# A change to a kernel

A Trainium2 kernel in Tile. Each change is traced through the code before it is run; then its result is given, and at the end why.

## The inputs

From the reference program:

~~~python
D_MODEL = 1024
BATCH = 1
SEQ = 256
DEPTH = 2
RWKV_HEADS = 8
RWKV_HEAD_DIM = 64
RWKV_WIDTH = RWKV_HEADS * RWKV_HEAD_DIM
DECAY_LORA = 64
AAA_LORA = 64
GATE_LORA = 128
RWKV_GN_EPS = 64e-5
RWKV_COLS = 3 * RWKV_WIDTH + DECAY_LORA + AAA_LORA + GATE_LORA
CONF_WIDTH = 256
CONF_CONV_WIDTH = 31
CONF_COLS = 2 * CONF_WIDTH
SHORT_WIDTH = 256
SHORT_CONV_WIDTH = 3
SHORT_COLS = 3 * SHORT_WIDTH
N_BRANCHES = 3
GATE_COLS = N_BRANCHES * D_MODEL
IN_COLS = RWKV_COLS + CONF_COLS + SHORT_COLS + GATE_COLS
D_FF = 2816
N_EXPERTS = 8
TOP_K = 2
EXPERT_FF = 2816
MOE_BLOCK = 256
LN_EPS = 1e-5
kernel_name = "hybrid_rwkv7_conformer_shortconv_moe_deepnorm"
~~~

The reference program's inputs, by name, type and shape:

~~~text
x: float32 [1, 256, 1024]
w_in: float32 [2, 1024, 6144]
rwkv_mu: float32 [2, 1792]
rwkv_w0: float32 [2, 512]
rwkv_w2: float32 [2, 64, 512]
rwkv_a0: float32 [2, 512]
rwkv_a2: float32 [2, 64, 512]
rwkv_g2: float32 [2, 128, 512]
rwkv_k_k: float32 [2, 512]
rwkv_k_a: float32 [2, 512]
rwkv_r_k: float32 [2, 8, 64]
rwkv_ln_g: float32 [2, 512]
rwkv_ln_b: float32 [2, 512]
rwkv_w_o: float32 [2, 512, 1024]
conf_dw: float32 [2, 31, 256]
conf_dw_b: float32 [2, 256]
conf_ln_g: float32 [2, 256]
conf_ln_b: float32 [2, 256]
conf_w_o: float32 [2, 256, 1024]
short_dw: float32 [2, 3, 256]
short_w_o: float32 [2, 256, 1024]
w_out: float32 [2, 1024, 1024]
ln1_g: float32 [2, 1024]
ln1_b: float32 [2, 1024]
ffn_w_gate: float32 [1, 1024, 2816]
ffn_w_up: float32 [1, 1024, 2816]
ffn_w_down: float32 [1, 2816, 1024]
moe_router: float32 [1, 1024, 8]
moe_w_gate: float32 [1, 8, 1024, 2816]
moe_w_up: float32 [1, 8, 1024, 2816]
moe_w_down: float32 [1, 8, 2816, 1024]
ln2_g: float32 [2, 1024]
ln2_b: float32 [2, 1024]
~~~

## The kernel

This version passes the check below. Parts that the changes do not touch are left out, as marked.

~~~python
import math
from contextlib import ExitStack
import numpy as np
import concourse.bass as bass
import concourse.bacc as bacc
import concourse.tile as tile
from concourse import mybir
from concourse.bass_utils import run_bass_kernel_spmd
F32 = mybir.dt.float32
F32R = mybir.dt.float32r
U32 = mybir.dt.uint32
I32 = mybir.dt.int32
AF = mybir.ActivationFunctionType
OP = mybir.AluOpType
AX = mybir.AxisListType
PSUM = bass.MemoryType.PSUM
D = 1024
T = 256
DEPTH = 2
NH = 8
CH = 4
FF = 2816
NE = 8
NJ = FF // 256
ALPHA = (2.0 * DEPTH) ** 0.25
LN_EPS = 1e-5
GN_EPS = 64e-5
EDEC = math.exp(-0.5)
R0, K0, V0, WA, PG, CF, SH, GT0 = 0, 4, 8, 12, 13, 14, 18, 24
PROJ_A = [(WA, PG), (K0, K0 + 1), (K0 + 2, K0 + 3), (R0, R0 + 1), (R0 + 2, R0 + 3),
          (V0, V0 + 1), (V0 + 2, V0 + 3)]
PROJ_B = [(CF, CF + 2), (CF + 1, CF + 3)]
PROJ_C = [(SH + 2, SH + 4), (SH + 3, SH + 5), (SH, SH + 1)]
PROJ_G = [(GT0 + 8 + n, GT0 + 16 + n) for n in range(8)]
PROJ_GA = [(GT0 + 2 * n, GT0 + 2 * n + 1) for n in range(4)]
RING, HL = 3, 3
CUT = (360,)
R2 = (2, 6), (3, 6)
STEPS = 1, 1, 1, 15
BIG = 4
LIMITS = 128, 64
LAG = 2
SPLITS = 3, 4, 3, 2, 3
PAR = {}
# ... lines 45 to 49 left out
NPAR = _n
# ... lines 51 to 54 left out
    def proj(w, pairs):
        for a, b in pairs:
            u = np.stack([w[:, c * 128:(c + 1) * 128].reshape(8, 128, 128) for c in (a, b)])
            units.append(u.transpose(2, 0, 1, 3).reshape(128, 2048))
    def outs(w, kt):
        n = 16 // kt
        u = w.reshape(kt, 128, 8 // n, n, 128).transpose(2, 1, 3, 0, 4)
        for g in range(8 // n):
            units.append(u[g].reshape(128, 2048))
    def rows(w):
        k = w.shape[0] // 256
        u = w.reshape(k, 2, 128, 1024).transpose(0, 2, 1, 3)
        for g in range(k):
            units.append(u[g].reshape(128, 2048))
# ... lines 69 to 99 left out
    def cm(a):
        return a.reshape(-1, 128).T
# ... lines 102 to 119 left out
class Net:
    A_TAGS = ("a", "Pi", "QR", "XV", "r", "k", "kk", "v", "RH")
    def __init__(self, ctx, tc, A, out, dbg=None, stop=None):
# ... lines 123 to 126 left out
        self.cst = ctx.enter_context(tc.tile_pool(name="cst", bufs=1))
        self.act = ctx.enter_context(tc.tile_pool(name="act", bufs=1))
        self.ring = ctx.enter_context(tc.tile_pool(name="ring", bufs=RING))
        self.hl = ctx.enter_context(tc.tile_pool(name="hl", bufs=HL))
        self.psA = ctx.enter_context(tc.tile_pool(name="psA", bufs=3, space=PSUM))
        self.psB = ctx.enter_context(tc.tile_pool(name="psB", bufs=5, space=PSUM))
# ... lines 133 to 137 left out
    def dump(self, name, ap):
        if name in self.dbg:
            self.nc.sync.dma_start(self.dbg[name], ap)
    def pa(self):
        return self.psA.tile([128, 512], F32, name="pa")
    def pb(self):
        return self.psB.tile([128, 512], F32, name="pb")
    def fetch(self, src=None):
# ... lines 146 to 149 left out
        raw = pool.tile([128, 2048], F32, name=name)
# ... lines 151 to 159 left out
    def pick(self, pools, i):
        i %= sum(n for _, n in pools)
        for p, n in pools:
            if i < n:
                return p
            i -= n
    def split(self, src):
        pool = self.pick(self.hls, self.nhl)
        self.nhl += 1
        with ExitStack() as es:
            for n, ins in self.gates:
                if self.nhl > n:
                    es.enter_context(self.tc.issue_after(ins.ins))
            hi = pool.tile([128, 1024], F32R, name="hi")
            self.nc.scalar.copy(hi, src)
            lo = pool.tile([128, 1024], F32R, name="lo")
            self.nc.vector.tensor_sub(lo, src, hi)
        return hi, lo
    def halves(self):
        raw = self.fetch()
        for h in range(2):
            yield self.split(raw[:, h * 1024:(h + 1) * 1024])
    def mm3(self, out, lh, ll, rh, rl, start, stop):
        mm = self.nc.tensor.matmul
        mm(out, lhsT=lh, rhs=rh, start=start, stop=False)
        mm(out, lhsT=lh, rhs=rl, start=False, stop=False)
        mm(out, lhsT=ll, rhs=rh, start=False, stop=stop)
    def after(self, n, ins):
        self.gates.append((self.nhl + n, ins))
    def hold(self, m, dve, act, n):
        if m:
            self.after(n, dve)
            self.after(n, act[1])
    def stt(self, out, a, s, b, op0=OP.mult, op1=OP.add):
        return self.nc.vector.scalar_tensor_tensor(out, a, s, b, op0=op0, op1=op1)
    def hilo(self, pool, src, shape, name, bufs=None):
        hi = pool.tile(shape, F32R, name=name + "h", bufs=bufs)
        lo = pool.tile(shape, F32R, name=name + "l", bufs=bufs)
        self.nc.scalar.copy(hi, src)
        self.nc.vector.tensor_sub(lo, src, hi)
        return hi, lo
    def constants(self):
        with self.tc.tile_pool(name="tmpc", bufs=1, side="right") as tp:
            self.constants_(tp)
    def constants_(self, tp):
        nc, cst, A = self.nc, self.cst, self.A
        jp = tp.tile([128, 128], I32, name="jp")
        nc.gpsimd.iota(jp, pattern=[[1, 128]], base=0, channel_multiplier=-1)
        self.ident = cst.tile([128, 128], F32, name="ident")
        nc.vector.tensor_scalar(self.ident, jp, 0.0, None, op0=OP.is_equal)
        self.upper = cst.tile([128, 128], F32, name="upper")
        nc.vector.tensor_scalar(self.upper, jp, 0.0, None, op0=OP.is_ge)
        ti = tp.tile([128, 128], I32, name="ti")
        nc.gpsimd.iota(ti, pattern=[[0, 2], [1, 64]], base=0, channel_multiplier=0)
        si = tp.tile([128, 1], I32, name="si")
        nc.gpsimd.iota(si, pattern=[[0, 1]], base=0, channel_multiplier=1)
        tf = tp.tile([128, 128], F32, name="tf")
        nc.vector.tensor_copy(tf, ti)
        pf = tp.tile([128, 1], F32, name="pf")
        nc.vector.tensor_copy(pf, si)
        half = tp.tile([128, 1], F32, name="half")
        nc.vector.tensor_scalar(half, pf, 64.0, None, op0=OP.is_ge)
        sf = tp.tile([128, 1], F32, name="sf")
        self.stt(sf, half, -64.0, pf)
        mask = self.mc.tile([128, 128], F32, name="mask")
# ... lines 225 to 227 left out
        sb = tp.tile([128, 1], F32, name="sb")
        ci = tp.tile([128, 1], I32, name="ci")
# ... lines 230 to 232 left out
        tb = tp.tile([128, 64], F32, name="tb")
        tbi = tp.tile([128, 64], I32, name="tbi")
        nc.gpsimd.iota(tbi, pattern=[[1, 4], [0, 16]], base=0, channel_multiplier=0)
        nc.vector.tensor_copy(tb, tbi)
        m1 = self.mc.tile([128, 64], F32, name="m1")
        m2 = self.mc.tile([128, 64], F32, name="m2")
        s2 = tp.tile([128, 1], F32, name="s2")
        t2 = tp.tile([128, 64], F32, name="t2")
# ... lines 241 to 246 left out
        self.od = self.mc.tile([128, 1], F32, name="od")
        nc.vector.tensor_single_scalar(ci, si, 1, op=OP.bitwise_and)
        nc.vector.tensor_copy(self.od, ci)
        self.ev = self.mc.tile([128, 1], F32, name="ev")
        nc.vector.tensor_scalar(self.ev, self.od, -1.0, 1.0, op0=OP.mult, op1=OP.add)
        self.nev = self.mc.tile([128, 1], F32, name="nev")
        nc.vector.tensor_scalar(self.nev, self.ev, -1.0, None, op0=OP.mult)
        eyei = tp.tile([128, 256], I32, name="eyei")
        nc.gpsimd.iota(eyei, pattern=[[1, 16], [-1, 16]], base=0, channel_multiplier=0)
        self.eye = self.mc.tile([128, 16, 16], F32, name="eye")
        nc.vector.tensor_scalar(self.eye.rearrange("p a b -> p (a b)"), eyei, 0.0, None, op0=OP.is_equal)
        self.bd = self.mc.tile([128, 128], F32, name="bd")
# ... lines 259 to 261 left out
        self.bdm = self.mc.tile([128, 128], F32, name="bdm")
        nc.vector.tensor_scalar(self.bdm, self.bd, 1.0 / 64.0, None, op0=OP.mult)
        self.hs = self.mc.tile([128, 4, 8], F32, name="hs")
# ... lines 265 to 268 left out
        self.hsm = self.mc.tile([128, 4, 8], F32, name="hsm")
        nc.vector.tensor_scalar(self.hsm, self.hs, 1.0 / 64.0, None, op0=OP.mult)
        pt = self.pb()
        self.hsT = self.mc.tile([8, 4, 128], F32, name="hsT")
# ... lines 273 to 275 left out
        self.onc = self.mc.tile([128, 128], F32, name="onc")
        nc.vector.memset(self.onc, 1.0 / 256.0)
        self.rst = self.mc.tile([128, 256], F32, name="rst")
        nc.vector.memset(self.rst, 1.0)
        nc.vector.memset(self.rst.rearrange("p (c t) -> p c t", t=64)[:, :, 0:1], 0.0)
        self.Sbd = [self.mc.tile([128, 4, 2, 64], F32, name=f"Sbd{i}") for i in range(2)]
        for t in self.Sbd:
            nc.vector.memset(t, 0.0)
        self.eps = cst.tile([128, 2], F32, name="eps")
        nc.vector.memset(self.eps[:, 0:1], LN_EPS)
        nc.vector.memset(self.eps[:, 1:2], GN_EPS)
    def params(self):
        nc = self.nc
        self.par = self.mc.tile([128, DEPTH, NPAR], F32, name="par")
        nc.gpsimd.dma_start(self.par, self.A["par"])
        self.omu = self.mc.tile([128, DEPTH, 18], F32, name="omu")
        nc.vector.tensor_scalar(self.omu[:, :, 0:14], self.par[:, :, 0:14], -1.0, 1.0, op0=OP.mult, op1=OP.add)
        ka = PAR["k_a"][0]
        nc.vector.tensor_scalar(self.omu[:, :, 14:18], self.par[:, :, ka:ka + 4], -1.0, 1.0, op0=OP.mult, op1=OP.add)
    def p(self, l, name, i):
        c = PAR[name][0] + i
        return self.par[:, l, c:c + 1]
    def start(self):
        nc, A = self.nc, self.A
        raw = self.ring.tile([128, 2048], F32, name="raw")
        w = A["wst"][0]
        self.unit = 1
        with self.tc.tile_pool(name="xin", bufs=1) as xp:
            xf = xp.tile([128, 8, T], F32, name="xf")
# ... lines 305 to 309 left out
            self.xTh = self.act.tile([128, 8, T], F32R, name="xTh")
            self.xTl = self.act.tile([128, 8, T], F32R, name="xTl")
# ... lines 312 to 316 left out
    def proj(self, region, hl):
        hi, lo = hl
        for k in range(8):
            s = slice(k * 128, (k + 1) * 128)
            self.mm3(region, hi[:, s], lo[:, s], self.xTh[:, k], self.xTl[:, k], k == 0, k == 7)
    def proj2(self):
        ps = self.pa()
        first, self.first = self.first, None
        for c, hl in enumerate(first or self.halves()):
            self.proj(ps[:, c * 256:(c + 1) * 256], hl)
        return ps
    def proj2_steps(self):
        ps = self.pa()
        for c, hl in enumerate(self.halves()):
            self.proj(ps[:, c * 256:(c + 1) * 256], hl)
            yield
        return ps
    def mixer(self, l):
        nc, tc = self.nc, self.tc
        other = self.fill(l)
        def step(n=1):
            for _ in range(n):
                next(other, None)
        W, WA_ = self.rwb, self.rw
        def t4(name, dt=F32, bufs=None):
            return (WA_ if name in self.A_TAGS else W).tile([128, 4, T], dt, name=name, bufs=bufs)
        dst = {"r": t4("r"), "k": t4("k"), "v": t4("v")}
        wa = W.tile([128, T], F32, name="Ls")
        pg = W.tile([128, T], F32, name="Tm")
        def shifted(ps, ct):
            t = W.tile([128, T], F32, name="sh", bufs=2)
            nc.gpsimd.memset(t[:, 0:1], 0.0)
            nc.scalar.activation(t[:, 1:T], ps[:, 0:T - 1], AF.Copy, scale=self.p(l, "mu", ct))
            o = wa if ct == WA else pg if ct == PG else dst["rkv"[ct // 4]][:, ct % 4, :]
            self.stt(o, ps, self.omu[:, l, ct:ct + 1], t)
        a = t4("a")
        P = W.tile([128, 16, 65], F32, name="P")
# ... lines 354 to 388 left out
        for pair in PROJ_A:
            ps = self.proj2()
            if pair[0] == WA:
                lora = self.ring.tile([128, 2048], F32, name="raw")[:, 0:1024]
# ... lines 393 to 405 left out
        kk = t4("kk")
# ... lines 407 to 410 left out
        ps = self.pb()
        for i in range(4):
            nc.tensor.matmul(ps[0:8, 0:T], lhsT=self.hs[:, i], rhs=sq[:, i], start=i == 0, stop=i == 3)
        d2 = W.tile([8, T], F32, name="d2")
        nc.vector.tensor_scalar(d2, ps[0:8, 0:T], 1e-24, None, op0=OP.max)
        nc.vector.reciprocal(d2, d2)
        QR = WA_.tile([128, 4, CH, 2, 64], F32, name="QR")
        BK = [W.tile([128, 4, 2, 64], F32, name="BK", bufs=5) for _ in range(CH)]
        c4 = "p a (c t) -> p a c t"
        Pv = P.rearrange("p (a c) t -> p a c t", c=CH)
        for i in range(4):
            t = W.tile([128, T], F32, name="sh", bufs=2)
# ... lines 423 to 442 left out
        PC = W.tile([128, 4, CH], F32, name="PC")
# ... lines 444 to 447 left out
        XV = WA_.tile([128, CH, NH, 64], F32, name="XV")
# ... lines 449 to 465 left out
        M = W.tile([128, 2, 2, NH, 128], F32, name="M")
# ... lines 467 to 476 left out
        for c in range(CH):
# ... lines 478 to 480 left out
            BKt.append(W.tile([128, NH, 64], F32, name="BK", bufs=5))
# ... lines 482 to 484 left out
        y = WA_.tile([128, 16, 32], F32, name="kk")
# ... lines 486 to 490 left out
        Ls = W.tile([128, 16, 16], F32, name="Ls")
        self.stt(Ls, y[:, :, 0:16], self.nev, y[:, :, 16:32], OP.mult, OP.subtract)
        Tm = W.tile([128, 16, 16], F32, name="Tm")
        nc.vector.tensor_copy(Tm, self.eye)
        tmp = W.tile([128, 256], F32, name="tmpT")
# ... lines 496 to 500 left out
        TT = WA_.tile([128, 16, 64], F32, name="r")
        TN = WA_.tile([128, 16, 64], F32, name="k")
        nc.gpsimd.memset(TT, 0.0)
        nc.gpsimd.memset(TN, 0.0)
        for dstT, view in ((TT, "p t s -> p t s"), (TN, "p t s -> p s t")):
            E = WA_.tile([128, 16, 2, 16], F32, name="RH")
# ... lines 507 to 514 left out
        LT = []
        for n, m in (("a", self.m1), ("Pi", self.m2)):
            Lt = WA_.tile([128, 16, 64], F32, name=n)
# ... lines 518 to 522 left out
        def behind(n):
            with tc.issue_after(last[-1].ins):
                step(n)
        def sysmm(lhsT, rhs):
            out = []
            for b in range(2):
                ps = self.pb()
                for s in (slice(0, 64), slice(64, 128)):
                    for n in range(8):
                        ins = nc.tensor.matmul(ps[s, n * 64:(n + 1) * 64], lhsT=lhsT[s, 8 * b + n],
                                               rhs=rhs[s, 8 * b + n], start=True, stop=True)
                out.append(ps.rearrange("p (n t) -> p n t", n=8))
            last.append(ins)
            return out
        U = W.tile([128, 16, 64], F32, name="tmp", bufs=2)
        for b, ps in enumerate(sysmm(LT[0], TN)):
# ... lines 539 to 548 left out
        U = W.tile([128, 16, 64], F32, name="tmp", bufs=2)
        for b, ps in enumerate(sysmm(LT[1], TN)):
# ... lines 551 to 558 left out
        O = t4("P")
        S = None
        for c in range(CH):
# ... lines 562 to 573 left out
            RH = WA_.tile([128, NH, 64], F32, name="RH")
# ... lines 575 to 610 left out
            S = Sn
# ... lines 612 to 622 left out
        ps = self.pb()
        for i in range(4):
            nc.tensor.matmul(ps[0:8, 0:T], lhsT=self.hsm[:, i], rhs=sq[:, i], start=i == 0, stop=i == 3)
        rs = W.tile([8, T], F32, name="d2")
# ... lines 627 to 646 left out
    def x_old(self, l):
        self.xo = []
        for m, n in enumerate(("r", "k")):
            t = self.rw.tile([128, D], F32, name=n)
            self.nc.gpsimd.dma_start(t, (self.A["xtok"] if l == 0 else self.xsave)[m])
            self.xo.append(t)
    def fill(self, l):
        nc, tc = self.nc, self.tc
        self.ybc = self.act.tile([128, 8, T], F32, name="ybc")
        yc = self.act.tile([128, 8, T], F32, name="ga")
        with tc.tile_pool(name="fl", bufs=1) as W:
            u = W.tile([128, 2, T + 30], F32, name="u")
            nc.gpsimd.memset(u[:, :, 0:30], 0.0)
            for i, pair in enumerate(PROJ_B):
                ps = yield from self.proj2_steps()
                sg = W.tile([128, T], F32, name="sg", bufs=2)
                nc.scalar.activation(sg, ps[:, T:2 * T], AF.Sigmoid)
                nc.vector.tensor_mul(u[:, i, 30:], ps[:, 0:T], sg)
            z = W.tile([128, 2, T + 2], F32, name="z")
            nc.gpsimd.memset(z[:, :, 0:2], 0.0)
            sy = W.tile([128, 2, T], F32, name="sy")
            for i, pair in enumerate(PROJ_C):
                ps = yield from self.proj2_steps()
                if i < 2:
                    sg = W.tile([128, T], F32, name="sg", bufs=2)
# ... lines 672 to 683 left out
            cv = W.tile([128, 2, T], F32, name="cv")
# ... lines 685 to 693 left out
            sq = W.tile([128, 2, T], F32, name="sy")
# ... lines 695 to 700 left out
            rs = W.tile([128, T], F32, name="sg", bufs=2)
# ... lines 702 to 724 left out
        self.ga = self.act.tile([128, 8, T], F32, name="ga")
# ... lines 726 to 728 left out
    def merge(self, l):
        nc = self.nc
        mh = self.rw.tile([128, 8, T], F32R, name="QR")
        ml = self.rw.tile([128, 8, T], F32R, name="XV")
        for g in range(2):
            raw = self.fetch()
            for hn in range(2):
# ... lines 736 to 744 left out
                t = self.rw.tile([128, 2, T], F32, name="RH")
# ... lines 746 to 749 left out
        self.acc = [self.pb() for _ in range(4)]
# ... lines 751 to 758 left out
    def out_mm(self, lh, ll, hl, m, k, last, ns=(0, 1)):
        for n in ns:
            s = slice(n * 512, (n + 1) * 512)
            self.mm3(self.acc[2 * m + n], lh, ll, hl[0][:, s], hl[1][:, s], k == 0, k == last)
    def ln_rows(self, idx, pool, names=("lnG", "lnB")):
        G = pool.tile([128, D], F32, name=names[0])
        B = pool.tile([128, D], F32, name=names[1])
        self.row_load(G, idx, 0)
        self.row_load(B, idx, 1)
        return G, B
    def row_load(self, t, idx, j):
        row = self.A["lnp"][idx, j]
        self.nc.gpsimd.dma_start(t, bass.AP(tensor=row.tensor, offset=row.offset, ap=[[0, 128], [1, D]]))
    def norm(self, m, src, G, B, out=None):
# ... lines 773 to 775 left out
        st = cst.tile([128, 2, 6], F32, name="st", bufs=2)
# ... lines 777 to 781 left out
        mv = cst.tile([128, 2], F32, name="mv", bufs=2)
        nc.vector.bn_aggr(mv, st)
        rs = cst.tile([128, 1], F32, name="rs", bufs=2)
# ... lines 785 to 793 left out
    def to_T(self, m, dst=None):
        nc = self.nc
        if dst is None:
            if m == 0:
                self.xTh = self.act.tile([128, 8, T], F32R, name="xTh")
                self.xTl = self.act.tile([128, 8, T], F32R, name="xTl")
            c = slice(m * 128, (m + 1) * 128)
            dst = self.xTh[:, :, c], self.xTl[:, :, c]
        ins = []
# ... lines 803 to 815 left out
    def ffn(self, l, W):
        nc = self.nc
        self.acc = None
        def down(m, j, hh, hl2, wd, ns=(0, 1)):
            for f in range(2):
                s = slice(m * 128, (m + 1) * 128)
                self.out_mm(hh[:, f, s], hl2[:, f, s], wd[f], m, 2 * j + f, 2 * NJ - 1, ns)
        todo = []
        for j in range(NJ):
            hh = W.tile([128, 2, T], F32R, name="hh", bufs=3)
            hl2 = W.tile([128, 2, T], F32R, name="hl2", bufs=3)
            for f in range(2):
                ps = self.proj2()
                sg = W.tile([128, T], F32, name="fs", bufs=2)
# ... lines 830 to 845 left out
    def route_consts(self):
        nc, C = self.nc, self.cst
        self.rt = C.tile([128, 8, NE], F32, name="rt")
        nc.gpsimd.dma_start(self.rt, self.A["router"])
        it = C.tile([128, 128], I32, name="it")
        nc.gpsimd.iota(it, pattern=[[1, 128]], base=0, channel_multiplier=0)
        self.io8 = C.tile([128, NE], F32, name="io8")
        nc.vector.tensor_copy(self.io8, it[:, 0:NE])
        self.slot = C.tile([128, 128], F32, name="slot")
        nc.vector.tensor_scalar(self.slot, it, 1.0, None, op0=OP.add)
        self.ones = C.tile([128, 128], F32, name="ones")
        nc.vector.memset(self.ones, 1.0)
        self.identr = C.tile([128, 128], F32R, name="identr")
        nc.vector.tensor_copy(self.identr, self.ident)
        self.slot2 = C.tile([128, 128], F32, name="slot2")
        nc.vector.tensor_copy(self.slot2[:, 0:64], self.slot[:, 0:64])
        nc.vector.tensor_copy(self.slot2[:, 64:128], self.slot[:, 0:64])
        self.fold = C.tile([128, 64], F32, name="fold")
        nc.vector.tensor_add(self.fold, self.ident[:, 0:64], self.ident[:, 64:128])
        self.tie = C.tile([128, NE], F32, name="tie")
        nc.vector.tensor_scalar(self.tie, self.io8, -1.0, float(NE - 1), op0=OP.mult, op1=OP.add)
        nc.vector.memset(self.tie[:, 0:1], 8192.0)
        self.posr = C.tile([128, 2, NE], F32, name="posr")
        self.wtr = C.tile([128, 2, NE], F32, name="wtr")
        self.sel = C.tile([128, 2, NE], F32, name="sel")
        self.pos = C.tile([128, 2, NE], F32, name="pos")
        self.wt = C.tile([128, 2, NE], F32, name="wt")
        self.top = C.tile([128, 2, 8], F32, name="top")
        self.oh8 = C.tile([128, 2, 2, NE], F32, name="oh8")
        self.lg = C.tile([128, 2, NE], F32, name="lg")
        self.xkh = self.xkl = None
    def route_mm(self, m, xT):
        ps = self.psr = self.pa()
        for k in range(8):
            ins = self.nc.tensor.matmul(ps[:, 0:NE], lhsT=xT[:, k], rhs=self.rt[:, k], start=k == 0, stop=k == 7)
        return ins
    def route(self, m):
        nc, C, ps = self.nc, self.cst, self.psr
        nc.vector.tensor_copy(self.lg[:, m], ps[:, 0:NE])
        nc.vector.max(self.top[:, m], self.lg[:, m])
        idx = C.tile([128, 8], U32, name="idx", bufs=2)
        nc.vector.max_index(idx, self.top[:, m], self.lg[:, m])
        xf = C.tile([128, 2], F32, name="idxf", bufs=2)
        nc.vector.tensor_copy(xf, idx[:, 0:2])
        for j in range(2):
            nc.vector.tensor_scalar(self.oh8[:, m, j], self.io8, xf[:, j:j + 1], None, op0=OP.is_equal)
        nc.vector.tensor_add(self.sel[:, m], self.oh8[:, m, 0], self.oh8[:, m, 1])
    def places(self):
        nc = self.nc
        for m in range(2):
            ps = self.pa()
            if m:
                nc.tensor.matmul(ps[:, 0:NE], lhsT=self.ones, rhs=self.sel[:, 0], start=True, stop=False)
            nc.tensor.matmul(ps[:, 0:NE], lhsT=self.upper, rhs=self.sel[:, m], start=m == 0, stop=True)
            nc.vector.tensor_mul(self.pos[:, m], ps[:, 0:NE], self.sel[:, m])
    def weights(self, W):
        nc, C = self.nc, self.cst
        ps = self.pb()
        for m in range(2):
            nc.tensor.matmul(ps[:, 0:NE], lhsT=self.ones, rhs=self.sel[:, m], start=m == 0, stop=m == 1)
        cnt = C.tile([128, NE], F32, name="cnt")
        nc.vector.tensor_copy(cnt, ps[:, 0:NE])
        self.rank(cnt, W)
        ex = C.tile([128, 2, 2], F32, name="ex")
# ... lines 910 to 912 left out
        den = C.tile([128, 2], F32, name="den")
# ... lines 914 to 922 left out
    def rank(self, cnt, W):
        nc, C = self.nc, self.cst
        tmp = W.tile([128, 256], F32, name="fs", bufs=2)
        key = C.tile([128, NE], F32, name="key")
# ... lines 927 to 930 left out
        rk = C.tile([128, NE], F32, name="rk")
        nc.vector.tensor_reduce(rk, sq, axis=AX.X, op=OP.add)
        self.perm = C.tile([128, NE, NE], F32, name="perm")
# ... lines 934 to 936 left out
        of = C.tile([128, NE], F32, name="of")
        nc.vector.tensor_reduce(of, sq, axis=AX.X, op=OP.add)
        self.order = C.tile([128, NE], I32, name="order")
        nc.vector.tensor_copy(self.order, of)
        self.permute(self.posr, self.pos, W)
        self.cap = C.tile([128, NE], F32, name="cap")
        nc.vector.tensor_scalar(self.cap, rk, float(BIG), float(LIMITS[0] - LIMITS[1]), op0=OP.is_lt, op1=OP.mult)
        nc.vector.tensor_scalar(self.cap, self.cap, float(LIMITS[1]), None, op0=OP.add)
        over = C.tile([128, NE], F32, name="over")
        nc.vector.tensor_sub(over, cnt, self.cap)
        most = C.tile([128, 1], F32, name="most")
        nc.vector.tensor_reduce(most, over, axis=AX.X, op=OP.max)
        nc.vector.tensor_scalar(most, most, 0.0, None, op0=OP.max)
        self.most = C.tile([128, 1], I32, name="mosti")
        nc.vector.tensor_copy(self.most, most)
    def permute(self, out, src, W):
        nc = self.nc
        t = W.tile([128, 256], F32, name="fs", bufs=2)[:, 0:128].rearrange("p (m a b) -> p m a b", m=2, a=NE)
        for m in range(2):
            nc.vector.tensor_mul(t[:, m], self.perm, src[:, m, None, :].to_broadcast([128, NE, NE]))
        nc.vector.tensor_reduce(out, t, axis=AX.X, op=OP.add)
    def one_hots(self, big, small, W):
        nc = self.nc
        oh = W.tile([128, 2, 256], F32R, name="ohm", bufs=2)
        ins = []
        for m in range(2):
            if big is not None:
                pos = self.posr if big else self.pos
                ins.append(nc.vector.tensor_scalar(oh[:, m, 0:128], self.slot, pos[:, m, big:big + 1], None,
                                                   op0=OP.is_equal))
            if small is not None:
                ins.append(nc.vector.tensor_scalar(oh[:, m, 128:256], self.slot2, self.posr[:, m, small:small + 1],
                                                   None, op0=OP.is_equal))
        return oh, ins
    def gather(self, oh, big, small, W):
        nc = self.nc
        a, b = (0 if big else 128), (192 if small else 128)
        w = b - a
        if big:
            xh = W.tile([128, 8, 128], F32R, name="xeh", bufs=2)
            xl = W.tile([128, 8, 128], F32R, name="xel", bufs=2)
        if small:
            xs = W.tile([128, 8, 128], F32R, name="xes", bufs=2)
        def mms(kp, pool):
            ps = pool()
            for kk in range(2):
                s = slice((2 * kp + kk) * 128, (2 * kp + kk + 1) * 128)
                o = ps[:, kk * w:(kk + 1) * w]
                for m in range(2):
                    nc.tensor.matmul(o, lhsT=self.xkh[:, m, s], rhs=oh[:, m, a:b], start=m == 0, stop=False)
                    nc.tensor.matmul(o, lhsT=self.xkl[:, m, s], rhs=oh[:, m, a:b], start=False, stop=m == 1)
            return ps[:, 0:2 * w].rearrange("p (k c) -> p k c", k=2)
        def parts(pv, kp):
            q = slice(2 * kp, 2 * kp + 2)
            if big:
                yield xh[:, q], xl[:, q], pv[:, :, 0:128]
            if small:
                yield xs[:, q, 0:64], xs[:, q, 64:128], pv[:, :, w - 64:w]
        def highs(pv, kp):
            for hi, _, src in parts(pv, kp):
                nc.scalar.copy(hi, src)
        def lows(pv, kp):
            return [nc.vector.tensor_sub(lo, src, hi) for hi, lo, src in parts(pv, kp)]
        return ((xh, xl) if big else None), (xs if small else None), mms, highs, lows
    def expert_unit(self, r, j, c):
        if r == 0:
            return self.A["wst"][self.base + 3 * j + c]
        if not self.who:
            for i in range(1, NE):
                self.who[i] = self.nc.values_load(self.order[0:1, i:i + 1], engines=(mybir.EngineType.SP,),
                                                  min_val=0, max_val=NE - 1)
        src = self.A["wst"][bass.ds(self.who[r] * (3 * NJ) + (self.base + 3 * j + c), 1)]
        return src.rearrange("a p c -> p (a c)")
    def moe(self, W):
        nc, tc = self.nc, self.tc
        acc = self.macc
        u, n = self.unit, sum(n for _, n in self.rings)
        order = [(self.pick(self.rings, u + i), "raw") for i in range(n)] + [(self.act, "ga")]
        self.cycle = [order[(i - u) % (n + 1)] for i in range(n + 1)]
        self.base, self.who = u, {}
        E = mybir.EngineType
        streams = [[(r, j) for r in range(BIG) for j in range(NJ)],
                   [(r, j) for r in range(BIG, NE) for j in range(NJ)]]
        steps = [streams[0].pop(0) for _ in range(2)]
        while streams[0] or streams[1]:
            for st in (streams[1], streams[0]):
                if st:
                    steps.append(st.pop(0))
        halves = []
        for i in range(len(steps) + LAG):
            if i < len(steps):
                halves += [(0, steps[i], h) for h in range(4)]
            if i >= LAG:
                halves += [(1, steps[i - LAG], f) for f in range(2)]
        later, now, seq = [], 0, 0
        def at(lag, fn):
            nonlocal seq
            seq += 1
            later.append((now + lag, seq, fn))
        def due(t):
            while True:
                ready = sorted(x for x in later if x[0] <= t)
                if not ready:
                    return
                later.remove(ready[0])
                ready[0][2]()
        xe, oht, Y, hid, gps, ohs = {}, {}, {}, {}, {}, {}
        def turn(r, lag):
            oh, c = ohs[r]
            def mm():
                ps = self.psB.tile([128, 512], F32R, name="pb")
                for m in range(2):
                    nc.tensor.transpose(ps[:, m * 128:(m + 1) * 128], oh[:, m, c:c + 128], self.identr)
                def cp():
                    oht[r] = W.tile([128, T], F32R, name="oht", bufs=4)
                    nc.scalar.copy(oht[r], ps[:, 0:T])
                at(4, cp)
            at(lag, mm)
        def coming(big, small, lag, gap):
            def go():
                oh, _ = self.one_hots(big, small, W)
                xb, xs, mms, highs, lows = self.gather(oh, big is not None, small is not None, W)
                if big is not None:
                    xe[big], ohs[big] = xb, (oh, 0)
                if small is not None:
                    xe[small], ohs[small] = xs, (oh, 128)
                for kp in range(4):
                    def pe(kp=kp):
                        pv = mms(kp, self.pb)
                        at(4, lambda: highs(pv, kp))
                        at(4, lambda: lows(pv, kp))
                    at(1 + gap * kp, pe)
                for i, r in enumerate((big, small)):
                    if r is not None:
                        turn(r, 4 * gap + 2 + 2 * i)
            at(lag, go)
        def hidden_big(r, j, ps):
            sg = W.tile([128, 256], F32, name="fs", bufs=2)
            nc.scalar.activation(sg, ps[:, 0:256], AF.Silu)
            nc.vector.tensor_mul(sg, sg, ps[:, 256:512])
            def turned():
                pt = self.pa()
                for f in range(2):
                    nc.tensor.transpose(pt[:, f * 128:(f + 1) * 128], sg[:, f * 128:(f + 1) * 128], self.ident)
                pv = pt[:, 0:256].rearrange("p (a t) -> p a t", a=2)
                def split():
                    hh = W.tile([128, 2, 128], F32R, name="hh", bufs=2)
                    hl = W.tile([128, 2, 128], F32R, name="hl2", bufs=2)
                    nc.scalar.copy(hh, pv)
                    nc.vector.tensor_sub(hl, pv, hh)
                    hid[r, j] = hh, hl
                at(3, split)
            at(1, turned)
        def hidden_small(r, j, ps):
            gu = W.tile([128, 512], F32, name="gu")
# ... lines 1092 to 1097 left out
            def act():
                sg = W.tile([128, 2, 64], F32, name="fs", bufs=2)
                nc.scalar.activation(sg, pv[:, 0:2], AF.Silu)
                nc.vector.tensor_mul(sg, sg, pv[:, 2:4])
                def split():
                    hh = W.tile([128, 2, 128], F32R, name="hh", bufs=2)
                    nc.scalar.copy(hh[:, :, 0:64], sg)
                    nc.vector.tensor_sub(hh[:, :, 64:128], sg, hh[:, :, 0:64])
                    hid[r, j] = (hh,)
                at(2, split)
            at(3, act)
        def scatter(r, quick=False):
            y = Y.pop(r)
            d = 0 if quick else 1
            def half(n):
                s = slice(n * 512, (n + 1) * 512)
                yh = W.tile([128, 512], F32R, name="yh", bufs=2)
                yl = W.tile([128, 512], F32R, name="yl", bufs=2)
                nc.scalar.copy(yh, y[n])
                nc.vector.tensor_sub(yl, y[n], yh)
                def mm(m):
                    ps = self.pb()
                    nc.tensor.matmul(ps, lhsT=oht[r][:, m * 128:(m + 1) * 128], rhs=yh, start=True, stop=False)
                    nc.tensor.matmul(ps, lhsT=oht[r][:, m * 128:(m + 1) * 128], rhs=yl, start=False, stop=True)
                    at(d, lambda: self.stt(acc[:, m, s], ps, self.wtr[:, m, r:r + 1], acc[:, m, s]))
                for m in range(2):
                    at(d * (1 + 2 * m), lambda m=m: mm(m))
            at(4 * d, lambda: half(0))
            at(6 * d, lambda: half(1))
        def product(kind, rj, i, hl):
            r, j = rj
            big = r < BIG
            hi, lo = hl
            if kind == 0:
                if i == 0:
                    gps[rj] = self.pa()
                ps = gps[rj]
                for kk in range(2):
                    k, s = 2 * i + kk, slice(kk * 512, (kk + 1) * 512)
                    if big:
                        self.mm3(ps, xe[r][0][:, k], xe[r][1][:, k], hi[:, s], lo[:, s], k == 0, k == 7)
                    else:
                        self.mm2(ps, xe[r][:, k], hi[:, s], lo[:, s], k == 0, k == 7)
                if i == 3:
                    del gps[rj]
                    at(4, lambda: (hidden_big if big else hidden_small)(r, j, ps))
            else:
                while rj not in hid:
                    x = min(later)
                    later.remove(x)
                    x[2]()
                if r not in Y:
                    Y[r] = [self.pb(), self.pb()]
                for n in range(2):
                    s = slice(n * 512, (n + 1) * 512)
                    first, last = j == 0 and i == 0, j == NJ - 1 and i == 1
                    h = hid[rj]
                    if big:
                        self.mm3(Y[r][n], h[0][:, i], h[1][:, i], hi[:, s], lo[:, s], first, last)
                    else:
                        self.mm2(Y[r][n], h[0][:, i], hi[:, s], lo[:, s], first, last)
                if i == 1:
                    del hid[rj]
                    if j == NJ - 1:
                        scatter(r, quick=now > len(halves) - 8)
        oh, ins = self.one_hots(0, None, W)
        xe[0], _, mms, highs, lows = self.gather(oh, True, False, W)
        ohs[0] = oh, 0
        for kp in range(4):
            pv = mms(kp, self.pa)
            highs(pv, kp)
            ins += lows(pv, kp)
        self.after(SPLITS[1], ins[SPLITS[4]])
        with tc.manual_schedule(engines={E.PE, E.DVE, E.Activation, E.SP}):
            raw = None
            for now, (kind, rj, i) in enumerate(halves):
                if i % 2 == 0:
                    raw = self.fetch(self.expert_unit(*rj, 2 if kind else i // 2))
                h = i % 2
                hl = self.split(raw[:, h * 1024:(h + 1) * 1024])
                product(kind, rj, i, hl)
                if now == 0:
                    at(1, lambda: self.weights(W))
                    for m in range(2):
                        at(3, lambda m=m: nc.scalar.mul(acc[:, m], self.xt[m], ALPHA))
                    coming(None, BIG, 2, 1)
                    turn(0, 12)
                r, j = rj
                if kind == 0 and i == 0 and j == 2 and 0 < r + 1 < BIG:
                    coming(r + 1, r + 1 + BIG, 1, 6)
                due(now)
            due(1 << 30)
    def mm2(self, out, l, rh, rl, start, stop):
        self.nc.tensor.matmul(out, lhsT=l, rhs=rh, start=start, stop=False)
        self.nc.tensor.matmul(out, lhsT=l, rhs=rl, start=False, stop=stop)
    def spill(self, W, base, after):
        nc, tc, K = self.nc, self.tc, self.cst
        most = nc.values_load(self.most[0:1, 0:1], min_val=0, max_val=T)
        wst = self.A["wst"]
        pos = K.tile([128, 2, NE], F32, name="spos")
        wt = K.tile([128, 2, NE], F32, name="swt")
        tmp = K.tile([128, 2, NE - 1], F32, name="rot")
        oh = W.tile([128, 2, 128], F32R, name="ohm", bufs=2)
        both = self.ring.tile([128, 2048], F32, name="raw")
        xe = both[:, 0:1024].rearrange("p (k t) -> p k t", k=8)
        ya = both[:, 1024:2048]
        oht = W.tile([128, T], F32, name="oht", bufs=4)
        raw = [W.tile([128, 512], F32, name=n, bufs=2) for n in ("yh", "yl", "yh", "yl")]
        sg = W.tile([128, 256], F32, name="fs", bufs=2)
        h = W.tile([128, 2, 128], F32, name="hh", bufs=2)
        ps, pt = self.pa(), self.pb()
        pr = self.psA.tile([128, 512], F32R, name="pa")
# ... lines 1210 to 1251 left out
    def run(self):
        nc, tc = self.nc, self.tc
        self.mixc = ExitStack()
        self.mc = self.mixc.enter_context(tc.tile_pool(name="mixc", bufs=1))
        self.start()
        dram = self.ctx.enter_context(tc.tile_pool(name="dram", bufs=1, space=bass.MemoryType.DRAM))
        self.xsave = dram.tile([2, 128, D], F32, name="xsave")
        for l in range(DEPTH):
            moe = l % 2
            rw = ExitStack()
            self.rw = W = rw.enter_context(tc.tile_pool(name=f"rw{l}", bufs=1, side="right", reuse_waits="tile"))
            with tc.tile_pool(name=f"rwb{l}", bufs=1, reuse_waits="tile") as self.rwb:
# ... lines 1264 to 1267 left out
            with tc.tile_pool(name=f"ring{l}", bufs=RING2, reuse_waits="tile") as R, \
                    tc.tile_pool(name=f"hl{l}", bufs=HL2, reuse_waits="tile") as H:
# ... lines 1270 to 1274 left out
                G, B = self.ln_rows(2 * l, W, ("kk", "v"))
                x = self.act.tile([128, 2, D], F32, name="ga")
                self.xt = [x[:, m] for m in range(2)]
                if moe:
                    self.macc = self.act.tile([128, 2, D], F32, name="ybc")
                    kh, kl = [self.act.tile([128, 2, D], F32R, name=n) for n in ("xTh", "xTl")]
                xT = []
                for m in range(2):
                    ins = self.norm(m, [self.acc[2 * m], self.acc[2 * m + 1]], G, B)
                    if moe:
                        xT.append(W.tile([128, 8, 128], F32, name=("a", "r")[m]))
# ... lines 1286 to 1307 left out
                with tc.tile_pool(name=f"ffn{l}", bufs=1, side="right", reuse_waits="tile") as W:
                    if not moe:
                        G, B = self.ln_rows(2 * l + 1, W)
# ... lines 1311 to 1316 left out
                    else:
# ... lines 1318 to 1320 left out
                        gb = self.ring.tile([128, 2, D], F32, name="raw")
# ... lines 1322 to 1324 left out
                        fin = self.ring.tile([128, 2, D], F32, name="raw")
                        def close():
                            for m in range(2):
                                self.norm(m, None, gb[:, 0], gb[:, 1], fin[:, m])
                                for n, q in enumerate((nc.sync, nc.scalar)):
                                    s = slice(n * 512, (n + 1) * 512)
                                    q.dma_start(self.out[m][:, s], fin[:, m, s])
# ... lines 1332 to 1336 left out
def kernel(**inputs):
# ... lines 1338 to 1340 left out
    for k, v in arrays.items():
        feed[f"in_{k}"] = v
        A[k] = nc.dram_tensor(f"in_{k}", v.shape, mybir.dt.from_np(v.dtype), kind="ExternalInput").ap()
    out = nc.dram_tensor("out_0_dram", (2, 128, D), F32, kind="ExternalOutput").ap()
# ... lines 1345 to 1350 left out
~~~

## The check

Each version is built for the chip and then run in the instruction-level simulator with its race detector on. The run must end, and the outputs must be finite and agree with the reference within bounds. A version can fail by a data race, a semaphore race, a deadlock, NaN or inf, wrong values, a read of memory that it has not written, or a refusal by the build. The simulator fills memory that was never written with NaN and refuses most reads of bytes that still belong to an earlier tile. Tile gives a tile its slot at its first write; tiles of one tag take their slots in the order in which the code first writes them, while other ready work may be reordered; a deadlock over slots is found when the kernel is built. The race detector takes semaphore waits and drains, with what follows from them, as order. Queue order serves between TensorE's matmuls and transposes, except in the row-tile case below; on another engine it does not order a compute instruction's write after an earlier compute instruction's read, whatever the distance. It also counts as data races, when nothing orders them, two engines on one PSUM bank and 32-partition quadrant, reads included; two matmuls from different row tiles of one tiling mode into one bank and quadrant; and two Pool instructions in which different Q7 cores both read or both write the same 16 partitions, the cores being counted from each operand's start partition. A wait on an engine's compute instruction covers its earlier compute instructions. Most reads of SBUF or PSUM bytes last written under another tensor's name are refused, padding included.

## Change 1, to the kernel above

~~~diff
--- before.py
+++ after.py
@@ -972,32 +972,22 @@
         nc = self.nc
         a, b = (0 if big else 128), (192 if small else 128)
         w = b - a
-        if big:
-            xh = W.tile([128, 8, 128], F32R, name="xeh", bufs=2)
-            xl = W.tile([128, 8, 128], F32R, name="xel", bufs=2)
-        if small:
-            xs = W.tile([128, 8, 128], F32R, name="xes", bufs=2)
-        def mms(kp, pool):
+        xb = W.tile([128, 2, 8, 128], F32R, name="xeb", bufs=2) if big else None
+        xs = W.tile([128, 8, 128], F32R, name="xes", bufs=2) if small else None
+        def mms(k, pool):
             ps = pool()
-            for kk in range(2):
-                s = slice((2 * kp + kk) * 128, (2 * kp + kk + 1) * 128)
-                o = ps[:, kk * w:(kk + 1) * w]
+            s = slice(k * 128, (k + 1) * 128)
+            for p, x in enumerate((self.xkh, self.xkl)):
                 for m in range(2):
-                    nc.tensor.matmul(o, lhsT=self.xkh[:, m, s], rhs=oh[:, m, a:b], start=m == 0, stop=False)
-                    nc.tensor.matmul(o, lhsT=self.xkl[:, m, s], rhs=oh[:, m, a:b], start=False, stop=m == 1)
-            return ps[:, 0:2 * w].rearrange("p (k c) -> p k c", k=2)
-        def parts(pv, kp):
-            q = slice(2 * kp, 2 * kp + 2)
+                    nc.tensor.matmul(ps[:, p * w:(p + 1) * w], lhsT=x[:, m, s], rhs=oh[:, m, a:b],
+                                     start=m == 0, stop=m == 1)
+            return ps[:, 0:2 * w].rearrange("p (h c) -> p h c", h=2)
+        def copies(pv, k):
+            if small:
+                nc.scalar.copy(xs[:, k].rearrange("p (h c) -> p h c", h=2), pv[:, :, w - 64:w])
             if big:
-                yield xh[:, q], xl[:, q], pv[:, :, 0:128]
-            if small:
-                yield xs[:, q, 0:64], xs[:, q, 64:128], pv[:, :, w - 64:w]
-        def highs(pv, kp):
-            for hi, _, src in parts(pv, kp):
-                nc.scalar.copy(hi, src)
-        def lows(pv, kp):
-            return [nc.vector.tensor_sub(lo, src, hi) for hi, lo, src in parts(pv, kp)]
-        return ((xh, xl) if big else None), (xs if small else None), mms, highs, lows
+                return nc.scalar.copy(xb[:, :, k], pv[:, :, 0:128])
+        return xb, xs, mms, copies
     def expert_unit(self, r, j, c):
         if r == 0:
             return self.A["wst"][self.base + 3 * j + c]
@@ -1017,7 +1007,9 @@
         E = mybir.EngineType
         streams = [[(r, j) for r in range(BIG) for j in range(NJ)],
                    [(r, j) for r in range(BIG, NE) for j in range(NJ)]]
-        steps = [streams[0].pop(0) for _ in range(2)]
+        steps = [streams[0].pop(0) for _ in range(3)]
+        for i in range(2):
+            steps += [streams[1].pop(0), streams[1].pop(0), streams[0].pop(0)]
         while streams[0] or streams[1]:
             for st in (streams[1], streams[0]):
                 if st:
@@ -1032,6 +1024,8 @@
         def at(lag, fn):
             nonlocal seq
             seq += 1
+            left = len(halves) - now
+            lag = min(lag, 1 if left < 10 else 2 if left < 18 else lag)
             later.append((now + lag, seq, fn))
         def due(t):
             while True:
@@ -1041,6 +1035,7 @@
                 later.remove(ready[0])
                 ready[0][2]()
         xe, oht, Y, hid, gps, ohs = {}, {}, {}, {}, {}, {}
+        self.spare = 0
         def turn(r, lag):
             oh, c = ohs[r]
             def mm():
@@ -1055,20 +1050,19 @@
         def coming(big, small, lag, gap):
             def go():
                 oh, _ = self.one_hots(big, small, W)
-                xb, xs, mms, highs, lows = self.gather(oh, big is not None, small is not None, W)
+                xb, xs, mms, copies = self.gather(oh, big is not None, small is not None, W)
                 if big is not None:
                     xe[big], ohs[big] = xb, (oh, 0)
                 if small is not None:
                     xe[small], ohs[small] = xs, (oh, 128)
-                for kp in range(4):
-                    def pe(kp=kp):
-                        pv = mms(kp, self.pb)
-                        at(4, lambda: highs(pv, kp))
-                        at(4, lambda: lows(pv, kp))
-                    at(1 + gap * kp, pe)
+                for k in range(8):
+                    def pe(k=k):
+                        pv = mms(k, self.pb)
+                        at(min(gap, 3), lambda: copies(pv, k))
+                    at(1 + gap * k, pe)
                 for i, r in enumerate((big, small)):
                     if r is not None:
-                        turn(r, 4 * gap + 2 + 2 * i)
+                        turn(r, 8 * gap + 4 + 4 * i)
             at(lag, go)
         def hidden_big(r, j, ps):
             sg = W.tile([128, 256], F32, name="fs", bufs=2)
@@ -1108,7 +1102,6 @@
             at(3, act)
         def scatter(r, quick=False):
             y = Y.pop(r)
-            d = 0 if quick else 1
             def half(n):
                 s = slice(n * 512, (n + 1) * 512)
                 yh = W.tile([128, 512], F32R, name="yh", bufs=2)
@@ -1119,11 +1112,16 @@
                     ps = self.pb()
                     nc.tensor.matmul(ps, lhsT=oht[r][:, m * 128:(m + 1) * 128], rhs=yh, start=True, stop=False)
                     nc.tensor.matmul(ps, lhsT=oht[r][:, m * 128:(m + 1) * 128], rhs=yl, start=False, stop=True)
-                    at(d, lambda: self.stt(acc[:, m, s], ps, self.wtr[:, m, r:r + 1], acc[:, m, s]))
+                    at(0 if quick else 2, lambda: self.stt(acc[:, m, s], ps, self.wtr[:, m, r:r + 1], acc[:, m, s]))
                 for m in range(2):
-                    at(d * (1 + 2 * m), lambda m=m: mm(m))
-            at(4 * d, lambda: half(0))
-            at(6 * d, lambda: half(1))
+                    if quick:
+                        mm(m)
+                    else:
+                        self.spare = max(self.spare, now + 1)
+                        at(self.spare - now, lambda m=m: mm(m))
+                        self.spare += 3
+            at(0 if quick else 4, lambda: half(0))
+            at(0 if quick else 9 if r >= BIG else 6, lambda: half(1))
         def product(kind, rj, i, hl):
             r, j = rj
             big = r < BIG
@@ -1135,7 +1133,7 @@
                 for kk in range(2):
                     k, s = 2 * i + kk, slice(kk * 512, (kk + 1) * 512)
                     if big:
-                        self.mm3(ps, xe[r][0][:, k], xe[r][1][:, k], hi[:, s], lo[:, s], k == 0, k == 7)
+                        self.mm3(ps, xe[r][:, 0, k], xe[r][:, 1, k], hi[:, s], lo[:, s], k == 0, k == 7)
                     else:
                         self.mm2(ps, xe[r][:, k], hi[:, s], lo[:, s], k == 0, k == 7)
                 if i == 3:
@@ -1160,14 +1158,13 @@
                     del hid[rj]
                     if j == NJ - 1:
                         scatter(r, quick=now > len(halves) - 8)
-        oh, ins = self.one_hots(0, None, W)
-        xe[0], _, mms, highs, lows = self.gather(oh, True, False, W)
+        oh, _ = self.one_hots(0, None, W)
+        xe[0], _, mms, copies = self.gather(oh, True, False, W)
         ohs[0] = oh, 0
-        for kp in range(4):
-            pv = mms(kp, self.pa)
-            highs(pv, kp)
-            ins += lows(pv, kp)
-        self.after(SPLITS[1], ins[SPLITS[4]])
+        for k in range(8):
+            ins = copies(mms(k, self.pa), k)
+            if k == 5:
+                self.after(SPLITS[1], ins)
         with tc.manual_schedule(engines={E.PE, E.DVE, E.Activation, E.SP}):
             raw = None
             for now, (kind, rj, i) in enumerate(halves):
@@ -1181,10 +1178,10 @@
                     for m in range(2):
                         at(3, lambda m=m: nc.scalar.mul(acc[:, m], self.xt[m], ALPHA))
                     coming(None, BIG, 2, 1)
-                    turn(0, 12)
+                    turn(0, 18)
                 r, j = rj
-                if kind == 0 and i == 0 and j == 2 and 0 < r + 1 < BIG:
-                    coming(r + 1, r + 1 + BIG, 1, 6)
+                if kind == 0 and i == 0 and j == 3 and 0 < r + 1 < BIG:
+                    coming(r + 1, r + 1 + BIG, 1, 4)
                 due(now)
             due(1 << 30)
     def mm2(self, out, l, rh, rl, start, stop):
~~~

### Trace

1. Hunks, in order.
 - `gather`: tags `xeh`/`xel` become one `xeb` of [128,2,8,128]. `mms` takes one k and puts the high product in columns 0:w and the low product in w:2w of one bank. `copies` is ScalarE only.
 - `steps`: three big steps first, then two groups small, small, big, then alternation.
 - `at`: lag cut to 2 or 1 near the end. `self.spare` is new.
 - `coming`: eight `pe` calls and a new lag for `turn`.
 - `scatter`: the `spare` counter spaces the `mm` calls (tag `pb`); quick calls `mm` at once.
 - `product`: indexes `xe[r][:, 0, k]` and `[:, 1, k]`.
 - Prelude: eight k on `pa`, with the gate on copy 5.
 - `turn(0, 18)`, trigger at j == 3, gap 4.

2. Shapes in `gather`. Big alone has w = 128, small alone a=128, b=192, w=64, and both w=192. The most used is 2w = 384 of 512 fp32, one bank. `pv` is [128,2,w]. `xb[:, :, k]` is [128,2,128] against `pv[:, :, 0:128]`. `xs[:, k]` split into h=2 is [128,2,64] against `pv[:, :, w-64:w]`, which is 0:64 for w=64 and 128:192 for w=192. Those are the small one-hot columns 128:192 of `oh`. The shapes close. Space: 2×4 KiB ×2 before, 2×8 KiB now, equal.

3. Does the second group in the bank spoil the first? For p=0, m=0 starts and m=1 stops; then p=1, m=0 starts again. The Trainium skill on PSUM says a first matmul clears the bits of the whole bank and not the data, and the p=0 columns get no further matmul. Matmuls complete in program order, so the high columns keep their sums.

4. Are the values the same? Before, high plus low were summed and split again. Now `self.xkh` gathered by a 0/1 matrix gives the high part, and `self.xkl` the low part. Their sum is the same x. An unused slot gives zero in both. ScalarE may read PSUM and write SBUF, and its output tiles are F32R as for the old `highs`. `product` reads index 0 as high and 1 as low, which matches `enumerate((self.xkh, self.xkl))`.

5. Step positions. Order: B0 B1 B2 S0 S1 B3 S2 S3 B4 S4 B5 S5 ... From n=5, Bn is step 2n; from n=4, Sn is step 2n+1. B43 is step 86 and S43 is 87, so 88 in all. For i ≥ 2 kind 0 starts at 6i-4; kind 1 of step i is at 6i+12 and 6i+13 up to step 85, then 524/525 and 526/527. There are 528 halves.

6. Is `xe[4]` complete before S0? `coming(None, BIG, 2, 1)` runs `go` at 2, after `weights` at 1 has made `posr`. `pe` runs at 3 to 10, copies at 4 to 11. S0 is step 3, first product at 14, so all eight k are written. `xe[1]`: the trigger is (0,3), step 5, now 26; `go` at 27, `pe` at 28, 32, ..., 56, copies at 31 to 59. Expert 1 starts at step 22, now 128.

7. Slots of `ohm` (2). The tile for (1,5) at 27 needs the first tile, last read by `turn(0, 18)` at 18. The tile for (2,6) at 165 needs the one of expert 4, whose `turn` is at 2+16 = 18. Both readers precede. `xeb`: copies for expert 2 begin after 165 and need `xb[0]`, last read by B10 (step 20) at 119. `xes` for 6 needs that of 4, last read by step 21 at 125. Closed by those positions.

8. Slots of `pb` (5). From 30, Y[0] and Y[4] hold four, leaving one. `pe` has period 4 and its copy comes at `min(gap, 3)` = 3, so the fifth is returned before the next `pe`. `turn(1)` is at 63 and `turn(5)` at 67, and at 67 the older sequence number puts the transposes of 5 before the copy of 1. TensorE then waits for that copy, the next one emitted on ScalarE, which needs only transposes already issued. No cycle. At 18 two `turn` tiles plus Y[0] make four.

9. `scatter(0)` at 133: half 0 at 137, `mm` at 138 and 141; half 1 at 139, `mm` at 144 and 147, with `stt` two later each. Y[1] is taken at 144, when Y[0] has been released by the copies at 137 and 139. `scatter(4)` at 139: half 0 at 143, half 1 at 148, `mm` at 150, 153, 156, 159. Y[5] at 150 needs y[1] of 4, read at 148. At 150: Y[1], Y[5] and one scatter tile, five. The next `mm` follows the `stt` at 152. The next gather starts at 166, past the last `stt` at 161.

10. `yh`/`yl` (2 each): the write at 143 needs the tile of 137, last read at 141. The write at 148 needs the tile of 139, last read at 147. The lag 9 for small experts gives exactly that. Middle rounds repeat with period 132: `scatter(1)` at 265, last `stt` near 293, next `go` at 297.

11. `oht` (4) is filled 0, 4, 1, 5, 2, 6, 3, 7. `oht[2]` is copied at 165+36+4 = 205, after the last read of `oht[0]` at 147. `oht[6]` follows at 209, after the last read of `oht[4]` at 159. `oht[4]` itself, copied at 22, is ready long before its scatter.

12. The tail. `left < 18` begins at now 511, `left < 10` at 519. Chains schedule their next link from inside the former one, so cutting a lag cannot reverse a printed chain. Step 86 ends its gate products at 515: Silu 517, transposes 518, split 520, needed at 524. Its `hh` slot was step 84's, read to 517. Step 87 reaches `hidden_small` at 522; if `hid` is late, `while rj not in hid` runs the pending links. Lines 1092 to 1097 are left out.

13. Quick scatter at 525 (525 > 520). Half 0 frees y[0] and issues two `mm`; half 1 frees y[1] and issues two more, then four `stt`. With Y[7] holding two, the fourth `mm` waits for the first `stt`. VectorE has only the two `yl` subtractions before it, neither depending on the blocked matmul. At 527 Y[3] is gone. No cycle.

14. Small pairs S0,S1 and S2,S3: single-buffer `gu` is written six halves apart, and `hh` lives to 6i+13. The first `hid`, step 0, is split at 11 and used at 12. `fs` holds a big `sg` one half and a small one two, which fits two slots.

15. Prelude and gate: with `small` false, `copies` returns the ScalarE copy, so `self.after` receives an instruction at k == 5. `split` then puts its ScalarE copies behind it. That copy depends on prelude matmuls and on `pa` tiles freed by earlier copies (3 slots), none of which need a gated split. The line of `run` that sets `HL2`, the depth of the layer's `hl` pool, is left out. No removed name (`highs`, `lows`, `ins +=`) remains in a printed line.

16. Weighing. The riskiest new access is the one spare `pb` slot shared by eight gather tiles, the turns and the scatters. It is closed by `min(gap, 3)` under gap 4 and by `self.spare += 3` over a `stt` lag of 2. No data hazard or wrong index was found. What remains is slot pressure through left-out lines. The forecast is that the version passes.

Verdict before the run: it passes the check (chance of passing: 84 in 100).

### Result

The version passed the check. It also gave the right result on a Trainium2 chip.

## Why change 1 passed

A near version read memory that it had not written, or went out of bounds:

~~~text
RuntimeError: Attempt to read data for sbuf tensor xes_7906 (id: 841) accessed memory that's potentially conflicting with
  - Pi_7128 (line 342, 
~~~

From that version to this one:

~~~diff
--- before.py
+++ after.py
@@ -1008,5 +1008,7 @@
         streams = [[(r, j) for r in range(BIG) for j in range(NJ)],
                    [(r, j) for r in range(BIG, NE) for j in range(NJ)]]
-        steps = [streams[0].pop(0) for _ in range(2)]
+        steps = [streams[0].pop(0) for _ in range(3)]
+        for i in range(2):
+            steps += [streams[1].pop(0), streams[1].pop(0), streams[0].pop(0)]
         while streams[0] or streams[1]:
             for st in (streams[1], streams[0]):
@@ -1034,4 +1036,5 @@
                 ready[0][2]()
         xe, oht, Y, hid, gps, ohs = {}, {}, {}, {}, {}, {}
+        self.spare = 0
         def turn(r, lag):
             oh, c = ohs[r]
@@ -1100,5 +1103,4 @@
         def scatter(r, quick=False):
             y = Y.pop(r)
-            d = 0 if quick else 1
             def half(n):
                 s = slice(n * 512, (n + 1) * 512)
@@ -1111,9 +1113,14 @@
                     nc.tensor.matmul(ps, lhsT=oht[r][:, m * 128:(m + 1) * 128], rhs=yh, start=True, stop=False)
                     nc.tensor.matmul(ps, lhsT=oht[r][:, m * 128:(m + 1) * 128], rhs=yl, start=False, stop=True)
-                    at(3 * d, lambda: self.stt(acc[:, m, s], ps, self.wtr[:, m, r:r + 1], acc[:, m, s]))
+                    at(0 if quick else 2, lambda: self.stt(acc[:, m, s], ps, self.wtr[:, m, r:r + 1], acc[:, m, s]))
                 for m in range(2):
-                    at(d * (1 + 4 * m + 6 * n), lambda m=m: mm(m))
-            at(4 * d, lambda: half(0))
-            at(6 * d, lambda: half(1))
+                    if quick:
+                        mm(m)
+                    else:
+                        self.spare = max(self.spare, now + 1)
+                        at(self.spare - now, lambda m=m: mm(m))
+                        self.spare += 3
+            at(0 if quick else 4, lambda: half(0))
+            at(0 if quick else 9 if r >= BIG else 6, lambda: half(1))
         def product(kind, rj, i, hl):
             r, j = rj
~~~

The easiest place to break is the first small expert's gather. The change turns four `pe` calls into eight. `coming(None, BIG, 2, 1)` runs `go` at 2, so `pe(k)` runs at 3+k and `copies` at 4+k, and k = 7 is written at 11. In the loop `due(now)` stands after `product(kind, rj, i, hl)`, so a copy due at 11 is emitted after the product of 11.

The near version kept `range(2)`. There expert 4's first step is step 2, with gate products at 8 to 11. The product at 11 reads k = 6 and 7, and column 7's copy comes later in the code. No write precedes that read, so no dependency can hold it back, and the bytes are still `Pi`'s. That fits the message "xes_7906 ... potentially conflicting with Pi_7128". It does not name the column, so k = 7 is likely.

Here `for _ in range(3)` makes that step number 3, with products at 14 to 17, after all eight copies. In the kernel before, `at(4, lambda: highs(pv, kp))` landed at 7 to 10 for four pairs read at 8 to 11, one turn ahead each time.

The check's refusal of bytes of an earlier tile decides it, with the emission order taken from the code.

The trace in hindsight. The forecast was right. Step 6 decided it: copies at 4 to 11, first product at 14. It did not spell out that `due(now)` follows `product`, which is what breaks the near version at 11. Step 16 ranked the spare `pb` slot as the riskiest access, while the near run points to the `xes` read that step 6 closes. Steps 12, 14 and 15 rested partly on left-out lines (`hidden_small`, the `hl` pools of `run`). The pass settles those for the check, the `pb` slot order of steps 8, 9 and 13 included. That the near version reached the simulator shows no deadlock over slots in its `scatter` spacing; its values are not settled by its run, which stopped at the read of `xes`.

To carry over. When a hand-scheduled producer is cut into more pieces, compute the turn of its last piece against the turn of its reader, and check which of the two is emitted first within one turn.
